# A change to a kernel

A Trainium2 kernel in raw Bass. Each change is traced through the code before it is run; then its result is given, and at the end why.

## The inputs

From the reference program:

~~~python
D_MODEL = 2048
BATCH = 1
SEQ = 256
DEPTH = 1
DEC_BATCH = 8
DEC_SEQ = 4
PAST_LEN = 256
PAGE_SIZE = 128
RW_HEADS = 16
RW_HEAD = 64
RW_WIDTH = RW_HEADS * RW_HEAD
D_DECAY_LORA = 96
D_AAA_LORA = 96
D_GATE_LORA = 128
RW_COLS = 3 * RW_WIDTH + D_DECAY_LORA + D_AAA_LORA + D_GATE_LORA
GN_EPS = 64e-5
ATT_HEADS = 8
KV_HEADS = 2
HEAD_DIM = 128
ATT_WIDTH = ATT_HEADS * HEAD_DIM
KV_WIDTH = KV_HEADS * HEAD_DIM
IDX_HEADS = 16
IDX_DIM = 64
IDX_W_SCALE = (IDX_HEADS * IDX_DIM) ** -0.5
TOPK_MAX = 256
Q_BLOCK = 128
ROPE_THETA = 10000.0
ATT_COLS = ATT_WIDTH + 2 * KV_WIDTH + IDX_HEADS * IDX_DIM + IDX_DIM + IDX_HEADS
GATE_COLS = 2 * D_MODEL
IN_COLS = RW_COLS + ATT_COLS + GATE_COLS
D_FF = 5632
CONV_W = 3
RMS_EPS = 1e-6
kernel_name = "rwkv7_dsa_gated_hybrid_step"
~~~

The reference program's inputs, by name, type and shape:

~~~text
x_prompt: float32 [1, 256, 2048]
x_sample: float32 [8, 4, 2048]
cache_k: float32 [1, 20, 128, 2, 128]
cache_v: float32 [1, 20, 128, 2, 128]
cache_kidx: float32 [1, 20, 128, 64]
state_wkv: float32 [1, 8, 16, 64, 64]
state_shift: float32 [1, 8, 3392]
state_conv: float32 [1, 8, 2, 5632]
page_table: int32 [8, 2]
norm1: float32 [1, 2048]
w_in: float32 [1, 2048, 10128]
rw_mu: float32 [1, 3392]
rw_w0: float32 [1, 1024]
rw_w2: float32 [1, 96, 1024]
rw_a0: float32 [1, 1024]
rw_a2: float32 [1, 96, 1024]
rw_g2: float32 [1, 128, 1024]
rw_k_k: float32 [1, 1024]
rw_k_a: float32 [1, 1024]
rw_r_k: float32 [1, 1024]
rw_lnx_w: float32 [1, 1024]
rw_lnx_b: float32 [1, 1024]
p_rw: float32 [1, 1024, 2048]
p_att: float32 [1, 1024, 2048]
w_o: float32 [1, 2048, 2048]
norm2: float32 [1, 2048]
w_up: float32 [1, 2048, 11264]
conv_w: float32 [1, 3, 5632]
conv_b: float32 [1, 5632]
w_down: float32 [1, 5632, 2048]
norm_f: float32 [2048]
~~~

## The kernel

This version passes the check below. Parts that the changes do not touch are left out, as marked.

~~~python
from contextlib import ExitStack
import numpy as np
import concourse.bass as bass
from concourse import mybir
F32 = mybir.dt.float32
F32R = mybir.dt.float32r
I32 = mybir.dt.int32
ALU = mybir.AluOpType
ACT = mybir.ActivationFunctionType
AX = mybir.AxisListType
P = 128
D_MODEL = 2048
SEQ = 256
DB, DS = 8, 4
NS = DB * DS
N = SEQ + NS
PAST = 256
PAGE = 128
HEADS_RW, HD = 16, 64
RW_WIDTH = HEADS_RW * HD
# ... lines 21 to 23 left out
AH, KVH, HDIM = 8, 2, 128
# ... lines 25 to 32 left out
KT = D_MODEL // P
FT = D_FF // P
RW_T = 27
ATT_T = 21
PAIRS = RW_WIDTH // P
E = 1 + SEQ + DB * (1 + DS)
TE = E - 1
T_LW, T_LA, T_LG = 24, 25, 26
T_Q, T_K, T_V, T_QI, T_KI = 27, 35, 37, 39, 47
FIRST_COLS = 24
# ... lines 43 to 45 left out
KEYS_S = PAST + DS
N_POOL = 20
BIGNEG = -1e30
MARK = -3e38
DK = 11
DU = FT // DK
# ... lines 52 to 54 left out
U_GATE = U_IN + RW_T + ATT_T
U_P = U_GATE + 2 * KT
U_O = U_P + KT
U_UP = U_O + KT
U_DOWN = U_UP + 2 * FT
def constants():
# ... lines 61 to 124 left out
    ks = np.arange(KEYS_S)
    a["causal_s"] = np.where(ks[None, :] <= PAST + (i % DS)[:, None], 0.0, BIGNEG)
# ... lines 127 to 129 left out
        ata[kx] = (o, v.shape[1])
        o += v.shape[1]
    return main, at, att, ata
MAIN_C, MAIN_AT, ATT_C, ATT_AT = constants()
ROPE_TILES = [T_KI] + [T_QI + i for i in range(8)] + [T_K, T_K + 1] + [T_Q + i for i in range(8)]
ATT_STEPS = [("sample", 0), (0, 0), (0, 1), (1, 0), (1, 1), ("sample", 1)]
# ... lines 136 to 142 stand in the diff
        self.eng, self.sem, self.n, self.base = eng, sem, 0, 0
    def mark(self, ins):
        ins.then_inc(self.sem, 1)
        self.n += 1
    def sync(self):
        self.eng.wait_ge(self.sem, self.base + self.n)
# ... lines 149 to 151 left out
    def repeat(self, count, per, body, first=0):
        start = self.base + self.n
        with self.eng.Fori(first, count) as i:
            self.base, self.n = i * per + (start - first * per), 0
            body(i)
            assert self.n == per, (self.n, per)
        self.base, self.n = start + (count - first) * per, 0
def rows_of(x):
    return x.rearrange("o p f -> (o p) f")
def step(x):
    return x.rearrange("p o f -> p (o f)")
# ... lines 163 to 168 left out
def build(nc, a, o):
# ... lines 170 to 173 left out
    def region(offset):
        def take(name, shape, dt=F32):
            t = nc.alloc_sbuf_tensor_at(name, shape, dt, offset=take.at)
            take.at += size_of(shape)
            assert take.at <= end, (name, take.at - end)
            return t
        take.at = offset
        return take
    m = region(start)
    MC = m("main_consts", [P, MAIN_C.shape[1]])
    PRM_ALL = m("pair_params_all", [P, PAIRS, NPRM])
    LMU = m("lora_mu", [P, 3])
    NORMS = m("norm_gains", [P, 3, KT])
    CONVP = m("conv_params", [P, FT, 4])
    PTAB = m("page_table", [1, 2 * DB], I32)
    WRAW = m("w_raw", [P, 2, KT, P])
    WHI = m("w_hi", [P, 2, KT, P], F32R)
    WLO = m("w_lo", [P, 2, KT, P], F32R)
    xn_at = m.at
    XN = m("x_split", [P, 2, KT, N], F32R)
    big = m.at
    m = region(big)
    XRAW = m("x_raw", [P, KT, N])
    SQ = m("squares", [P, 2, N])
    RSTD = m("rstd", [P, N])
    m = region(big)
    COLS = m("cols", [P, RW_T + ATT_T, E])
# ... lines 201 to 204 left out
    KC = m("k_cache", [P, 4, KVH, PAST])
    VC = m("v_cache", [P, 4, 2, KVH * HDIM])
# ... lines 207 to 210 left out
    QIS = m("qi_sample", [P, DB, 8, DS])
# ... lines 212 to 219 left out
    RELU = m("relu", [P, 2, 2 * SEQ + 16])
# ... lines 221 to 223 left out
    VTOK = m("v_tok", [P, 2, KVH * HDIM])
    m = region(big + (4 * (RW_T + 8) * E + 31) // 32 * 32)
    GATES = m("gates", [P, 2 * KT, N])
    r0 = m.at
    m = region(r0)
# ... lines 229 to 236 left out
    m = region(r0)
    PEXP = m("decay_exp", [P, 3, N])
    m = region(r0)
# ... lines 240 to 245 left out
    m = region(r0)
# ... lines 247 to 250 left out
    m = region(r_end)
# ... lines 252 to 268 left out
    TS = m("t_inv_s", [NS, 2, NS])
    L2S = m("l2_s", [NS, 2, NS])
    SPR = m("state_prod", [P, 2, NS])
    RS = m("rhs_s", [NS, P])
    US = m("u_s", [NS, P])
    PRM = m("pair_params", [P, NPRM])
# ... lines 275 to 280 stand in the diff
    HSQ = m("h_squares", [P, 2, N])
    HRSTD = m("h_rstd", [P, N])
    m = region(big)
    XF = m("act_split", [P, 2, FT, N], F32R)
    CPREV = m("conv_prev", [P, FT, 2 * DB])
    COUT = m("conv_out", [P, FT, 2 + 2 * DB])
    GX = m("gate_ext", [P, 2, GE])
    CV = m("conv", [P, 2, 2, CE])
    m = region(xn_at)
    H2 = m("h2", [P, KT, N])
    YO = m("y_out", [P, KT, N])
    m = region(big + size_of([P, 2 * FT, N]))
    FSQ = m("f_squares", [P, 2, N])
    FRSTD = m("f_rstd", [P, N])
    def cst(name, rows=P):
        off, w = MAIN_AT[name]
        return MC[0:rows, off:off + w]
# ... lines 298 to 300 left out
    ident, mean_ones, head_ones = cst("ident"), cst("mean_ones"), cst("head_ones")
# ... lines 302 to 308 left out
    with ExitStack() as ctx:
        BK = [ctx.enter_context(nc.psum_tensor(f"bank{i}", [P, 512], F32)) for i in range(8)]
        sems = {}
        def sem(name):
            if name not in sems:
                sems[name] = ctx.enter_context(nc.semaphore(name))
            return sems[name]
        block = ctx.enter_context(nc.Block())
        mm, tr = nc.tensor.matmul, nc.tensor.transpose
        actv = nc.scalar.activation
        V = nc.vector
        FORI_UP, FORI_P = FT // 2, KT // 4
        colsv = COLS[:].rearrange("p (g j) e -> p g j e", j=4)
        rwv = COLS[:, 0:24, :].rearrange("p (j h) e -> p j h e", j=3)
# ... lines 323 to 330 stand in the diff
                    sp.wait_ge(sem("w_split"), n - 1)
                dst = WRAW[:, slot, 0:kt, :].rearrange("p k c -> p (k c)")
                sp.dma_start(dst, src).then_inc(sem(f"w_in{slot}"), 16)
            def section(name, u0, count, per, kt=KT):
                src = a[name].rearrange("(g j) p f -> g j p f", j=per)
                def body(g):
                    for j in range(per):
                        one = src[g, j] if isinstance(g, int) else rows_of(src[bass.ds(g, 1), j])
                        load(g * per + (u0 + j), j % 2, one, kt)
                if u0 == 0:
                    body(0)
                with sp.Fori(1 if u0 == 0 else 0, count // per) as g:
# ... lines 343 to 345 left out
            section("w_p", U_P, KT, 4)
            section("w_o", U_O, KT, 4)
            section("w_up", U_UP, 2 * FT, 4)
            section("w_down", U_DOWN, KT * DU, 8, DK)
            sp.wait_ge(sem("att_out"), 16 * 4)
            sp.wait_ge(sem("sout_done"), 16 * PAIRS)
            sp.wait_ge(sem("stout_done"), 32 * PAIRS)
            sp.wait_ge(sem("out_done"), 16 * 5)
        def settle(eng):
            eng.wait_ge(sem("x_split"), 4)
# ... lines 356 to 359 left out
        def n_ge2(n):
            return not isinstance(n, int) or n >= 2
        def split_lo(eng, n, slot, kt=KT):
            eng.wait_ge(sem("w_hi"), n + 1)
            eng.tensor_tensor(WLO[:, slot, 0:kt], WRAW[:, slot, 0:kt], WHI[:, slot, 0:kt].bitcast(F32),
                             ALU.subtract).then_inc(sem("w_split"), 1)
        def split_hi(act, n, slot, kt=KT):
            act.wait_ge(sem(f"w_in{slot}"), unit_landed(n, slot))
            if n_ge2(n):
                act.wait_ge(sem("unit_done"), n - 1)
            actv(WHI[:, slot, 0:kt], WRAW[:, slot, 0:kt], ACT.Copy).then_inc(sem("w_hi"), 1)
        def unit_landed(n, slot):
# ... lines 372 to 402 stand in the diff
            made = [0]
            def fill(count):
                while count and made[0] < FIRST_COLS * KT:
                    j, k = divmod(made[0], KT)
                    todo = min(count, KT - k)
                    n = FIRST_COLS + j
                    if k == 0:
                        pe.wait_ge(sem("w_split"), n + 1)
                        pe.wait_ge(sem("unit_out"), n - 1)
                    ins = blocks(n, j % 2, range(k, k + todo), BK[j % 2][:, 0:N], XN, k == 0, k + todo == KT)
                    if k + todo == KT:
                        ins.then_inc(sem("unit_done"), 1)
                    made[0] += todo
                    count -= todo
            pe.wait_ge(sem("att_c_in"), 16)
            pe.wait_ge(sem("unit_out"), FIRST_COLS)
            pe.wait_ge(sem("slots"), 1)
            for i, t in enumerate(ROPE_TILES):
# ... lines 421 to 423 left out
                mm(BK[2 + i % 2][:, 0:TE], rot, COLS[:, t, 1:E], start=True, stop=True).then_inc(sem("rot"), 1)
                fill(FILL_ROPE)
            for qt in range(2):
                ins = tr(BK[4][:, qt * P:(qt + 1) * P], COLS[:, T_LW, 1 + qt * P:1 + (qt + 1) * P], ident)
            ins.then_inc(sem("wi_t"), 1)
            mm(BK[5][:, 0:NS], acst("sel_head"), samples(COLS[:, T_LW, 1 + SEQ:E], 5), start=True,
# ... lines 430 to 432 left out
            for c in range(4):
# ... lines 434 to 438 left out
                for b2 in range(2):
                    b = 2 * c + b2
                    for par in range(2):
                        r = slice(64 * par, 64 * par + 64)
# ... lines 443 to 445 left out
                        ins = mm(out[:, PAST:KEYS_S], q, COLS[r, T_KI, SEQ + DS * b:SEQ + DS * b + DS],
# ... lines 447 to 451 left out
            fill(FILL_TOPK_S)
            for n in range(4, 20):
                qt, i = divmod(n - 4, 8)
# ... lines 455 to 468 left out
            def sample_scores(half):
                pe.wait_ge(sem("bias_ready"), 1)
                pe.wait_ge(sem("q_grouped"), half + 1)
                pe.wait_ge(sem("kv_in"), 16 * 32 * (half + 1))
                mm(BK[7][:, 0:KEYS_S], acst("sel_query", NS)[:, half * P:(half + 1) * P], BIASS[:], start=True, stop=False,
                   skip_group_check=True)
                for b in range(4):
                    out = BK[7][32 * b:32 * b + 32]
                    for g in range(KVH):
# ... lines 478 to 480 left out
                        ins = mm(out[:, PAST:KEYS_S], q, COLS[:, T_K + g, c0:c0 + DS], start=False, stop=g == 1,
                                 skip_group_check=True)
# ... lines 483 to 555 left out
            def pair(it):
                pos = [0]
                def fill(count):
                    while count:
# ... lines 560 to 562 left out
                        if k == 0:
                            pe.wait_ge(sem("w_split"), n + 1)
                            pe.wait_ge(sem("unit_out"), n - 1)
                        ins = blocks(n, j % 2, range(k, k + todo), BK[j % 2][:, 0:N], XN, k == 0, k + todo == KT)
                        if k + todo == KT:
                            ins.then_inc(sem("unit_done"), 1)
# ... lines 569 to 572 left out
                pe.wait_ge(sem("pair_done"), v)
# ... lines 574 to 581 left out
                mm(BK[6][:, 0:N], LORA[:, 2, :], COLS[:, T_LG, 0:N], start=True, stop=True).then_inc(sem("g_mm"), 1)
# ... lines 583 to 673 left out
                def rhs_mm(c):
# ... lines 675 to 683 left out
                    for e, h in enumerate(halves):
                        mm(BK[7][h, c * CH:(c + 1) * CH], TOK[:, tt, 2 * P + e * 64:2 * P + e * 64 + 64],
                           MK[:, tt, e, P + 64 * (c % 2):P + 64 * (c % 2) + 64], start=False, stop=False,
                           skip_group_check=True)
# ... lines 688 to 695 left out
                def state_mm(c):
# ... lines 697 to 700 left out
                    for e, h in enumerate(halves):
                        ins = mm(BK[7][h, c * CH:(c + 1) * CH], UU[r, e * 64:e * 64 + 64],
                                 MB[r, tt, e, P + 64 * (c % 2):P + 64 * (c % 2) + 64], start=False, stop=True,
                                 skip_group_check=True)
# ... lines 705 to 717 left out
                mm(BK[2][0:NS, 0:P], SPR[:, 0, :], ident, start=True, stop=False, skip_group_check=True)
                for e in range(2):
                    ins = mm(BK[2][0:NS, e * 64:e * 64 + 64], MKS[:, e, 0:NS], TOKS[:, 2 * P + e * 64:2 * P + e * 64 + 64],
                             start=False, stop=True, skip_group_check=True)
# ... lines 722 to 737 left out
                for e, h in enumerate(halves):
# ... lines 739 to 744 left out
                for e, h in enumerate(halves):
                    mm(BK[7][h, SEQ:N], US[:, e * 64:e * 64 + 64], MBS[:, e, NS:2 * NS], start=True, stop=False,
                       skip_group_check=True)
                    mm(BK[7][h, SEQ:N], TOKS[:, 2 * P + e * 64:2 * P + e * 64 + 64], MKS[:, e, NS:2 * NS], start=False,
                       stop=True, skip_group_check=True)
# ... lines 750 to 762 left out
            with pe.Fori(0, PAIRS) as it:
                pair(it)
            def p_units(g):
                for j in range(4):
                    n = g * 4 + (U_P + j)
                    pe.wait_ge(sem("w_split"), n + 1)
# ... lines 769 to 778 stand in the diff
            def o_units(g):
                for j in range(4):
                    n = g * 4 + (U_O + j)
                    pe.wait_ge(sem("w_split"), n + 1)
# ... lines 783 to 801 stand in the diff
            pe.wait_ge(sem("act_split"), FT)
            pe.wait_ge(sem("up_out"), FT)
            def down_units(g):
                for j in range(2 * DU):
                    n = g * (2 * DU) + (U_DOWN + j)
                    tile, q = divmod(j, DU)
# ... lines 808 to 820 stand in the diff
                                   (LMU, "lora_mu", "lmu_in"), (AC, "att_c", "att_c_in"),
                                   (CONVP, "conv_params", "convp_in")):
# ... lines 823 to 842 stand in the diff
            def in_units(g):
                for j in range(4):
                    n = g * 4 + j
                    act.wait_ge(sem("unit_done"), n + 1)
                    if isinstance(g, int):
                        tile = COLS[:, FIRST_COLS + n, :]
                    else:
                        tile = step(colsv[:, bass.ds(g + FIRST_COLS // 4, 1), j, :])
                    unit_out(tile, j)
                    split_hi(act, n + 2, j % 2)
            def unit_out(tile, j):
                actv(tile[:, 1:1 + SEQ], BK[j % 2][:, 0:SEQ], ACT.Copy)
                actv(samples(tile[:, 1 + SEQ:E], 5), by_request(BK[j % 2][:, SEQ:N]), ACT.Copy).then_inc(sem("unit_out"), 1)
            in_units(0)
            with act.Fori(1, FIRST_COLS // 4) as g:
                in_units(g)
            made = [0, 0]
            def filled(count):
                made[0] = min(made[0] + count, FIRST_COLS * KT)
                while made[1] < made[0] // KT:
                    n = FIRST_COLS + made[1]
                    act.wait_ge(sem("unit_done"), n + 1)
                    unit_out(COLS[:, made[1], :], n % 2)
                    split_hi(act, n + 2, n % 2)
                    made[1] += 1
            filled(FILL_ROPE * len(ROPE_TILES))
            act.wait_ge(sem("roped"), len(ROPE_TILES))
            for g in range(KVH):
                actv(RT[:, g, 0:SEQ], COLS[:, T_V + g, 1:1 + SEQ], ACT.Copy)
                ins = actv(by_request(RT[:, g, SEQ:N]), samples(COLS[:, T_V + g, 1 + SEQ:E], 5), ACT.Copy)
# ... lines 873 to 875 left out
            act.dma_start(o["k"], COLS[:, T_K:T_K + KVH, 0:N]).then_inc(sem("att_out"), 16)
            act.dma_start(o["ki"], COLS[0:ID, T_KI, 0:N]).then_inc(sem("att_out"), 16)
# ... lines 878 to 882 left out
            filled(FILL_TOPK_S)
            for n in range(4, 20):
# ... lines 885 to 892 left out
                filled(FILL_DOTS)
            filled(FILL_TOPK)
            act.wait_ge(sem("v_t"), 1)
            act.wait_ge(sem("bias_ready"), 1)
            actv(VTOK[:].rearrange("p k f -> p (k f)"), BK[4][:], ACT.Copy).then_inc(sem("v_tok"), 1)
# ... lines 898 to 904 left out
            for n, (kind, which) in enumerate(ATT_STEPS):
# ... lines 906 to 920 left out
                if kind == "sample":
                    actv(PRT[:, 0:2 * P], BK[4][:, 0:2 * P], ACT.Copy)
                    actv(PRT[0:DS, 2 * P:3 * P], BK[4][0:DS, 2 * P:3 * P], ACT.Copy).then_inc(sem("p_sb"), 1)
                else:
                    actv(PRT[:, 0:512], BK[4][:], ACT.Copy).then_inc(sem("p_sb"), 1)
# ... lines 926 to 933 left out
                else:
                    actv(COLS[:, T_Q + 4 * which:T_Q + 4 * which + 4, kind * P:(kind + 1) * P],
                         BK[6][:].rearrange("p (r q) -> p r q", r=4), ACT.Copy).then_inc(sem("o_sb"), 1)
# ... lines 937 to 940 left out
            actv(COLS[0:LORA_W, T_LW, 0:N], RKV[0:LORA_W, 0, :], ACT.Tanh)
            actv(COLS[0:LORA_A, T_LA, 0:N], RKV[0:LORA_A, 1, :], ACT.Copy)
            actv(COLS[:, T_LG, 0:N], RKV[:, 2, :], ACT.Tanh, scale=0.5).then_inc(sem("lora_act"), 1)
            act.wait_ge(sem("att_out"), 4 * 16)
            def pair(it):
                v = it + 1
                halves = [slice(0, 64), slice(64, 128)]
                def stream(j):
                    n = it * 4 + (U_GATE + j)
                    act.wait_ge(sem("unit_done"), n + 1)
                    actv(step(gatesv[:, bass.ds(it, 1), j, :]), BK[j % 2][:, 0:N], ACT.Tanh,
                         scale=0.5).then_inc(sem("unit_out"), 1)
                    split_hi(act, n + 2, j % 2)
                act.wait_ge(sem("rkv"), v)
                actv(SQK[:], RKV[:, 1, :], ACT.Square, scale=PRM[:, PR_KK:PR_KK + 1]).then_inc(sem("kk_sq"), 1)
# ... lines 956 to 961 left out
                actv(step(rwv[:, 2, bass.ds(it, 1), 0:N]), BK[6][:, 0:N], ACT.Copy).then_inc(sem("g_sb"), 1)
# ... lines 963 to 969 left out
                actv(TOK[:, 0, :], BK[2][:, 0:3 * P], ACT.Copy)
                actv(TOK[:, 1, :], BK[3][:, 0:3 * P], ACT.Copy)
                actv(TOKS[:], BK[7][0:NS, 0:3 * P], ACT.Copy).then_inc(sem("tok_sb"), 1)
                stream(0)
                def evac(dst, bank, k):
                    act.wait_ge(sem("inv_mm"), v * 8 - 8 + k)
                    actv(dst[:].rearrange("p u f -> p (u f)"), BK[bank][:], ACT.Copy).then_inc(sem("inv_u"), 1)
# ... lines 977 to 984 left out
                for x in range(2):
                    src = BK[3][:, 0:DB * 2 * DS].rearrange("p (b x t) -> p x b t", b=DB, x=2)[:, x]
                    ins = actv(by_request(SPR[:, x, :]), src, ACT.Copy)
                ins.then_inc(sem("s0"), 1)
                act.wait_ge(sem("y_centred"), v)
                actv(YQ[:], YS[:], ACT.Square).then_inc(sem("y_sq"), 1)
                act.wait_ge(sem("y_var_sb"), v)
                actv(YQ[:], YQ[:], ACT.Sqrt).then_inc(sem("y_std"), 1)
# ... lines 993 to 1006 stand in the diff
                for j in range(4):
                    n = g * 4 + (U_P + j)
                    if isinstance(g, int):
                        dst = XM[:, 0, j, :]
                    else:
                        dst = step(xmv[:, 0, bass.ds(g, 1), j, :])
                    act.wait_ge(sem("unit_done"), n + 1)
                    split_hi(act, n + 2, j % 2)
                    act.wait_ge(sem("merge_sum"), g * 4 + (j + 1))
                    actv(dst, MG[:, 2 * (j % 2), :], ACT.Copy, scale=0.5).then_inc(sem("merge_hi"), 1)
# ... lines 1017 to 1035 stand in the diff
            def up_units(g):
                for j in range(2):
                    n = g * 4 + (U_UP + 2 * j)
                    act.wait_ge(sem("unit_done"), n + 1)
                    if not (isinstance(g, int)):
                        act.wait_ge(sem("conv_used"), g * 2 + (j - 1))
                    actv(GX[:, j, 2:2 + SEQ], BK[0][:, 0:SEQ], ACT.Copy)
                    actv(samples(GX[:, j, 2 + SEQ:GE], 6), by_request(BK[0][:, SEQ:N]), ACT.Copy).then_inc(sem("gate_out"), 1)
                    split_hi(act, n + 2, 0)
                    act.wait_ge(sem("conv_done"), g * 2 + (j + 1))
                    actv(CV[:, j, 1, :], CV[:, j, 0, :], ACT.Silu).then_inc(sem("silu"), 1)
                    split_hi(act, n + 3, 1)
                    act.wait_ge(sem("up_out"), g * 2 + (j + 1))
                    dst = XF[:, 0, j, :] if isinstance(g, int) else step(xfv[:, 0, bass.ds(g, 1), j, :])
                    actv(dst, CV[:, j, 0, 0:N], ACT.Copy).then_inc(sem("glu_hi"), 1)
            up_units(0)
            with act.Fori(1, FORI_UP) as g:
                up_units(g)
            act.wait_ge(sem("conv_done"), FT)
            act.dma_start(o["conv"], COUT[:]).then_inc(sem("out_done"), 16)
# ... lines 1056 to 1105 stand in the diff
            pool.dma_start(SIN[:], a["state_s"][0]).then_inc(sem("sin_in"), 16)
            def pair(it, last):
                v = it + 1
                n = it * 4 + U_GATE
                split_lo(pool, n + 2, 0)
                if not last:
                    pool.wait_ge(sem("g_mm"), v)
                    pool.dma_start(LORA[:], rows3(a["lora"][bass.ds(it + 1, 1)])).then_inc(sem("lora_in"), 16)
                split_lo(pool, n + 3, 1)
                split_lo(pool, n + 4, 0)
                pool.wait_ge(sem("state_s_done"), v)
                dst = a_or(o["wkv_s"], it)
                pool.dma_start(dst, SIN[:]).then_inc(sem("sout_done"), 16)
                pool.wait_ge(sem("state"), v * 5)
                for e, h in enumerate((slice(0, 64), slice(64, 128))):
                    pool.dma_start(a_or(o["wkv_p"], it)[h, :], STT[h, h]).then_inc(sem("stout_done"), 16)
                split_lo(pool, n + 5, 1)
                pool.wait_ge(sem("sout_done"), v * 16)
                if not last:
                    pool.dma_start(SIN[:], rows3(a["state_s"][bass.ds(it + 1, 1)])).then_inc(sem("sin_in"), 16)
                pool.wait_ge(sem("stout_done"), v * 32)
                if not last:
                    pool.tensor_tensor(STT[:], ident, ident, ALU.subtract).then_inc(sem("state"), 1)
            def rows3(x):
                return x.rearrange("o p a b -> (o p) a b")
            def a_or(x, it):
                if isinstance(it, int):
                    return x[it]
                x = x[bass.ds(it, 1)]
                return rows3(x) if len(x.shape) == 4 else rows_of(x)
            with pool.Fori(0, PAIRS - 1) as it:
                pair(it, False)
            pair(PAIRS - 1, True)
        @block.vector
        def _(dve):
            st = Steps(dve, sem("dve_step"))
            dve.wait_ge(sem("norms_in"), 16)
            def norm(k, rstd, src, dst, gain, split):
                dve.wait_ge(sem("norm_sq_used"), KT * (k + 1))
# ... lines 1145 to 1162 stand in the diff
            V.memset(COLS[:, RW_T:, 1 + SEQ:E:5], 0.0)
            dve.wait_ge(sem("shp_in"), 16)
            V.tensor_copy(COLS[:, 0:RW_T, 1 + SEQ:E:5], SHP[:]).then_inc(sem("slots"), 1)
            V.memset(QZ[:].rearrange("p g b h t -> p (g b h t)"), 0.0)
            def in_units(g):
                for j in range(4):
                    split_lo(dve, g * 4 + (j + 2), j % 2)
            in_units(0)
            with dve.Fori(1, FIRST_COLS // 4) as g:
                in_units(g)
            dve.wait_ge(sem("att_c_in"), 16)
            for i, t in enumerate(ROPE_TILES):
                kind = "head" if t < T_V else "idx"
                dve.wait_ge(sem("rot"), i + 1)
                V.tensor_tensor(RT[:, 0, :], BK[2 + i % 2][:, 0:TE], acst("sin_" + kind), ALU.mult).then_inc(sem("rot_used"), 1)
                st.done(V.tensor_tensor(RT[:, 1, :], COLS[:, t, 1:E], acst("cos_" + kind), ALU.mult))
                dve.wait_ge(sem("rot_used"), i + 1)
                st.mark(V.tensor_tensor(COLS[:, t, 0:SEQ], RT[:, 0, 0:SEQ], RT[:, 1, 0:SEQ], ALU.add))
                if T_QI <= t < T_KI:
                    dst = QIS[:, :, t - T_QI, :]
                else:
                    dst = by_request(COLS[:, t, SEQ:N])
                V.tensor_tensor(dst, samples(RT[:, 0, SEQ:TE], 5), samples(RT[:, 1, SEQ:TE], 5),
# ... lines 1186 to 1209 left out
            for n in range(4, 20):
                qt, i = divmod(n - 4, 8)
                dve.wait_ge(sem("relu"), n + 1)
                for par in range(2):
                    src = RELU[:, n % 2, par * SEQ:(par + 1) * SEQ]
                    w = WI[:, qt, 2 * i + par:2 * i + par + 1]
                    base = ACC[:, qt, :] if i or par else acst("causal")[:, qt * SEQ:(qt + 1) * SEQ]
                    ins = V.scalar_tensor_tensor(ACC[:, qt, :], src, w, base, ALU.mult, ALU.add)
# ... lines 1218 to 1265 left out
            V.tensor_copy(SHO[:, :, 1:1 + DB], COLS[:, 0:RW_T, SEQ + 5:E:5]).then_inc(sem("shift_out"), 1)
# ... lines 1267 to 1278 left out
            mix(COLS[:, T_LW:T_LG + 1, :], RKV, LMU).then_inc(sem("lora_mix"), 1)
# ... lines 1280 to 1282 left out
            V.tensor_scalar(PRM_ALL[:, :, PR_A0H], PRM_ALL[:, :, PR_A0H], 0.5, None, ALU.mult).then_inc(sem("pair_done"), 1)
            dve.wait_ge(sem("pair_done"), 1)
            def pair(it):
# ... lines 1286 to 1291 left out
                src = rwv[:, :, bass.ds(it, 1), :].rearrange("p j o e -> p (j o) e")
                mix(src, RKV, PRM).then_inc(sem("rkv"), 1)
# ... lines 1294 to 1321 left out
                V.tensor_tensor(step(rwv[:, 1, bass.ds(it, 1), 0:N]), BK[4][:, 0:N], v_, ALU.mult).then_inc(sem("bonus"), 1)
# ... lines 1323 to 1401 left out
                for e in range(2):
                    for dst, val in ((UM, US[:, e * HD:(e + 1) * HD]), (VM, TOKS[:, 2 * P + e * HD:2 * P + (e + 1) * HD])):
                        ins = V.tensor_tensor(dst[:, e, :].rearrange("p (b f) -> p b f", b=DB), spread(val, 1, [NS, DB, HD]),
# ... lines 1405 to 1422 left out
                V.scalar_tensor_tensor(YS[:], BK[3][:, 0:N], -1.0 / HD, YS[:], ALU.mult, ALU.add).then_inc(sem("y_centred"), 1)
# ... lines 1424 to 1427 left out
                st.done(V.tensor_tensor(YS[:], YS[:], YQ[:], ALU.mult))
                st.done(V.tensor_scalar(YS[:], YS[:], prm(PR_LW), prm(PR_LB), ALU.mult, ALU.add))
                st.done(V.tensor_tensor(YS[:], YS[:], step(rwv[:, 1, bass.ds(it, 1), 0:N]), ALU.add))
                dve.wait_ge(sem("g_sb"), v)
                V.tensor_tensor(step(rwv[:, 0, bass.ds(it, 1), 0:N]), YS[:], step(rwv[:, 2, bass.ds(it, 1), 0:N]),
# ... lines 1433 to 1446 stand in the diff
                    m1 = g * 4 + (j + 1)
                    b, s0 = 2 * (j % 2), 2 * (j % 2)
                    if isinstance(g, int):
                        ga, gb, hi, lo = GATES[:, j, :], GATES[:, KT + j, :], XM[:, 0, j, :], XM[:, 1, j, :]
                    else:
                        ga, gb = step(gatesv[:, bass.ds(g, 1), j, :]), step(gatesv[:, bass.ds(g + KT // 4, 1), j, :])
                        hi, lo = (step(xmv[:, x, bass.ds(g, 1), j, :]) for x in range(2))
                    dve.wait_ge(sem("unit_done"), n + 1)
                    if not (isinstance(g, int) and j < 2):
# ... lines 1456 to 1460 left out
                    split_lo(dve, n + 2, j % 2)
                    dve.wait_ge(sem("merge_hi"), m1)
                    V.scalar_tensor_tensor(lo, MG[:, s0, :], 0.5, hi.bitcast(F32), ALU.mult, ALU.subtract).then_inc(sem("merged"), 1)
            p_units(0)
            with dve.Fori(1, FORI_P) as g:
                p_units(g)
            def o_units(g):
                for j in range(4):
                    n = g * 4 + (U_O + j)
                    t = H[:, j, :] if isinstance(g, int) else step(hv[:, bass.ds(g, 1), j, :])
# ... lines 1471 to 1481 stand in the diff
            dve.wait_ge(sem("convp_in"), 16)
            xfv = XF[:].rearrange("p x (g j) n -> p x g j n", j=2)
            cpv = CPREV[:].rearrange("p (g j) n -> p g j n", j=2)
            cov = COUT[:].rearrange("p (g j) n -> p g j n", j=2)
            cfv = CONVP[:].rearrange("p (g j) n -> p g j n", j=2)
            def up_pair(g, j):
                n = g * 4 + (U_UP + 2 * j)
                p1 = g * 2 + (j + 1)
                if isinstance(g, int):
                    prev, out, cf, hi, lo = CPREV[:, j, :], COUT[:, j, :], CONVP[:, j, :], XF[:, 0, j, :], XF[:, 1, j, :]
                else:
                    prev, out, cf = (step(x[:, bass.ds(g, 1), j, :]) for x in (cpv, cov, cfv))
                    hi, lo = (step(xfv[:, x, bass.ds(g, 1), j, :]) for x in range(2))
# ... lines 1495 to 1504 left out
                split_lo(dve, n + 2, 0)
                dve.wait_ge(sem("silu"), p1)
                dve.wait_ge(sem("unit_done"), n + 2)
# ... lines 1508 to 1511 left out
                split_lo(dve, n + 3, 1)
                dve.wait_ge(sem("glu_hi"), p1)
                V.tensor_tensor(lo, c[:, 0:N], hi.bitcast(F32), ALU.subtract).then_inc(sem("act_split"), 1)
# ... lines 1515 to 1517 left out
            st.repeat(FORI_UP, UP_STEPS, lambda g: (up_pair(g, 0), up_pair(g, 1)), first=1)
            dve.wait_ge(sem("h_back"), 16)
            h2v = H2[:].rearrange("p (g j) n -> p g j n", j=2)
            def down_units(g, count=2 * DU):
                for j in range(2 * DU):
                    n = g * (2 * DU) + (U_DOWN + j)
                    tile, q = divmod(j, DU)
                    if q == DU - 1:
                        dve.wait_ge(sem("unit_done"), n + 1)
                        t = H2[:, 2 * g + tile, :] if isinstance(g, int) else step(h2v[:, bass.ds(g, 1), tile, :])
                        V.tensor_tensor(t, t, BK[tile][:, 0:N], ALU.add).then_inc(sem("down_out"), 1)
                    if j < count:
                        split_lo(dve, n + 2, j % 2, DK)
            with dve.Fori(0, KT // 2 - 1) as g:
                down_units(g)
            down_units(KT // 2 - 1, 2 * DU - 2)
            norm(2, FRSTD, H2, YO, 2, False)
def units(w, tiles=None):
# ... lines 1536 to 1617 left out
~~~

## The check

Each version is built for the chip and then run in the instruction-level simulator with its race detector on. The run must end, and the outputs must be finite and agree with the reference within bounds. A version can fail by a data race, a semaphore race, a deadlock, NaN or inf, wrong values, a read of memory that it has not written, or a refusal by the build. The simulator fills memory that was never written with NaN and refuses most reads of bytes that still belong to an earlier tile.

## Change 1, to the kernel above

~~~diff
--- before.py
+++ after.py
@@ -136,7 +136,7 @@
 PAIR_STEPS = 20
 UP_STEPS = 6
 POOL_LOADS_FROM = 13
-FILL_ROPE, FILL_TOPK_S, FILL_DOTS, FILL_TOPK, FILL_SCORES, FILL_SOFTMAX, FILL_P_T = 4, 24, 2, 64, 8, 8, 10
+FILL_ROPE, FILL_TOPK_S, FILL_DOTS, FILL_TOPK, FILL_SCORES, FILL_SOFTMAX, FILL_P_T = 4,24,2,64,8,8,10
 (PR_MUR, PR_MUK, PR_MUV, PR_A0H, PR_KK, PR_KA, PR_RK, PR_LW, PR_LB, NPRM) = range(10)
 class Steps:
     def __init__(self, eng, sem):
@@ -275,6 +275,8 @@
     PC = m("chunk_decay", [P, NCH + DB])
     m = region(big)
     XM = m("merged_split", [P, 2, KT, N], F32R)
+    m = region(big)
+    HN = m("h_normed", [P, KT, N])
     m = region(r0)
     H = m("h", [P, KT, N])
     MG = m("merge_tmp", [P, 4, N])
@@ -323,8 +325,10 @@
         gatesv = GATES[:].rearrange("p (g j) n -> p g j n", j=4)
         @block.sync
         def _(sp):
-            sp.dma_start(XRAW[:], a["x"]).then_inc(sem("x_in"), 16)
-            sp.dma_start(MC[:], a["main_c"]).then_inc(sem("main_c_in"), 16)
+            for i in range(4):
+                sp.dma_start(XRAW[:, 4 * i:4 * i + 4, :], a["x"][:, 4 * i:4 * i + 4, :]).then_inc(sem(f"x_in{i}"), 16)
+                if i == 0:
+                    sp.dma_start(MC[:], a["main_c"]).then_inc(sem("main_c_in"), 16)
             sp.dma_start(NORMS[:], a["norms"]).then_inc(sem("norms_in"), 16)
             def load(n, slot, src, kt=KT):
                 if not isinstance(n, int) or n >= 2:
@@ -372,31 +376,30 @@
             return (n - slot) * 8 + 16
         @block.tensor
         def _(pe):
-            def norm_sum(k, squares):
-                for t in range(KT):
-                    pe.wait_ge(sem("norm_sq"), KT * k + t + 1)
-                    mm(BK[2][:, 0:N], mean_ones, squares[:, t % 2, :], start=t == 0,
-                       stop=t == KT - 1).then_inc(sem("norm_sq_used"), 1)
-            def blocks(n, slot, ks, out, rhs, first=True, last=True, kt=KT):
+            def norm_sum(k, t, slot, squares):
+                pe.wait_ge(sem("norm_sq"), t + (KT * k + 1))
+                mm(BK[2][:, 0:N], mean_ones, squares[:, slot, :], start=isinstance(t, int) and t == 0, stop=True,
+                   skip_group_check=True).then_inc(sem("norm_sq_used"), 1)
+            def blocks(n, slot, ks, out, rhs, first=True, last=True, k_from=0, split_from=None):
                 for k in ks:
-                    hi, lo, w, wl = rhs[:, 0, k0(k, rhs)], rhs[:, 1, k0(k, rhs)], WHI[:, slot, k], WLO[:, slot, k]
+                    if split_from is not None and k % 4 == 0:
+                        pe.wait_ge(sem("x_split"), split_from + k // 4 + 1)
+                    hi, lo, w, wl = rhs[:, 0, k_from + k], rhs[:, 1, k_from + k], WHI[:, slot, k], WLO[:, slot, k]
                     mm(out, wl, hi, start=first and k == ks[0], stop=False, skip_group_check=True)
                     mm(out, w, lo, start=False, stop=False, skip_group_check=True)
                     ins = mm(out, w, hi, start=False, stop=last and k == ks[-1], skip_group_check=True)
                 return ins
-            koff = [0]
-            def k0(k, rhs):
-                return k + koff[0]
             pe.wait_ge(sem("main_c_in"), 16)
-            norm_sum(0, SQ)
-            pe.wait_ge(sem("x_split"), 4)
+            for t in range(KT):
+                norm_sum(0, t, t % 2, SQ)
             def in_units(g):
                 for j in range(4):
                     n = g * 4 + j
                     pe.wait_ge(sem("w_split"), n + 1)
                     if n_ge2(n):
                         pe.wait_ge(sem("unit_out"), n - 1)
-                    blocks(n, j % 2, range(KT), BK[j % 2][:, 0:N], XN).then_inc(sem("unit_done"), 1)
+                    blocks(n, j % 2, range(KT), BK[j % 2][:, 0:N], XN,
+                           split_from=0 if isinstance(g, int) and j == 0 else None).then_inc(sem("unit_done"), 1)
             in_units(0)
             with pe.Fori(1, FIRST_COLS // 4) as g:
                 in_units(g)
@@ -769,10 +772,14 @@
                     if not (isinstance(g, int) and j < 2):
                         pe.wait_ge(sem("p_out"), g * 4 + (j - 1))
                     b = 2 * (j % 2)
-                    blocks(n, j % 2, range(0, 8), BK[b][:, 0:N], XN)
-                    blocks(n, j % 2, range(8, 16), BK[b + 1][:, 0:N], XN).then_inc(sem("unit_done"), 1)
+                    if isinstance(g, int) and j == 0:
+                        pe.wait_ge(sem("o_split"), 1)
+                    blocks(n, j % 2, range(8, 16), BK[b + 1][:, 0:N], XN)
+                    if isinstance(g, int) and j == 0:
+                        pe.wait_ge(sem("o_split"), 2)
+                    blocks(n, j % 2, range(0, 8), BK[b][:, 0:N], XN).then_inc(sem("unit_done"), 1)
             pe.wait_ge(sem("unit_out"), U_P)
-            pe.wait_ge(sem("o_split"), 4)
+            pe.wait_ge(sem("y_centred"), PAIRS)
             p_units(0)
             with pe.Fori(1, FORI_P) as g:
                 p_units(g)
@@ -783,19 +790,21 @@
                     if not (isinstance(g, int) and j < 2):
                         pe.wait_ge(sem("h_sum"), g * 4 + (j - 1))
                     blocks(n, j % 2, range(KT), BK[j % 2][:, 0:N], XM).then_inc(sem("unit_done"), 1)
+                    if not (isinstance(g, int) and j == 0):
+                        norm_sum(1, g * 4 + (j - 1), (j - 1) % 2, HSQ)
             pe.wait_ge(sem("merged"), KT)
             o_units(0)
             with pe.Fori(1, FORI_P) as g:
                 o_units(g)
-            norm_sum(1, HSQ)
-            pe.wait_ge(sem("x_split"), 8)
+            norm_sum(1, KT - 1, (KT - 1) % 2, HSQ)
             def up_units(g):
                 for j in range(4):
                     n = g * 4 + (U_UP + j)
                     pe.wait_ge(sem("w_split"), n + 1)
                     if not (isinstance(g, int) and j < 2):
                         pe.wait_ge(sem("up_out" if j % 2 else "gate_out"), g * 2 + (j // 2))
-                    blocks(n, j % 2, range(KT), BK[j % 2][:, 0:N], XN).then_inc(sem("unit_done"), 1)
+                    blocks(n, j % 2, range(KT), BK[j % 2][:, 0:N], XN,
+                           split_from=4 if isinstance(g, int) and j == 0 else None).then_inc(sem("unit_done"), 1)
             up_units(0)
             with pe.Fori(1, FORI_UP) as g:
                 up_units(g)
@@ -808,13 +817,14 @@
                     pe.wait_ge(sem("w_split"), n + 1)
                     if q == 0 and not isinstance(g, int):
                         pe.wait_ge(sem("down_out"), g * 2 + (tile - 1))
-                    koff[0] = q * DK
-                    blocks(n, j % 2, range(DK), BK[tile][:, 0:N], XF, q == 0, q == DU - 1).then_inc(sem("unit_done"), 1)
-                koff[0] = 0
+                    blocks(n, j % 2, range(DK), BK[tile][:, 0:N], XF, q == 0, q == DU - 1,
+                           k_from=q * DK).then_inc(sem("unit_done"), 1)
+                    if q == 1 and not (isinstance(g, int) and tile == 0):
+                        norm_sum(2, g * 2 + (tile - 1), (tile - 1) % 2, FSQ)
             down_units(0)
             with pe.Fori(1, KT // 2) as g:
                 down_units(g)
-            norm_sum(2, FSQ)
+            norm_sum(2, KT - 1, (KT - 1) % 2, FSQ)
         @block.scalar
         def _(act):
             for dst, src, name in ((SHP, "shift_prev", "shp_in"), (PRM_ALL, "pair_params", "prm_in"),
@@ -823,20 +833,24 @@
                 if dst is not SHP and dst is not AC:
                     act.dma_start(dst[:], a[src]).then_inc(sem(name), 16)
             for t in range(KT):
-                act.wait_ge(sem("x_in"), 16)
+                if t % 4 == 0:
+                    act.wait_ge(sem(f"x_in{t // 4}"), 16)
                 if t >= 2:
                     act.wait_ge(sem("norm_sq_used"), t - 1)
                 actv(SQ[:, t % 2, :], XRAW[:, t, :], ACT.Square).then_inc(sem("norm_sq"), 1)
-            def norm_tail(k, rstd, tiles, split):
+            def norm_root(k, rstd):
                 act.wait_ge(sem("norm_ms"), k + 1)
                 actv(rstd[:], rstd[:], ACT.Sqrt).then_inc(sem("norm_rms"), 1)
-                if split:
-                    for i in range(4):
-                        act.wait_ge(sem("normed"), 4 * k + i + 1)
-                        actv(XN[:, 0, 4 * i:4 * i + 4, :], tiles[:, 4 * i:4 * i + 4, :], ACT.Copy).then_inc(sem("x_hi"), 1)
+            def norm_hi(k, tiles, i):
+                act.wait_ge(sem("normed"), 4 * k + i + 1)
+                actv(XN[:, 0, 4 * i:4 * i + 4, :], tiles[:, 4 * i:4 * i + 4, :], ACT.Copy).then_inc(sem("x_hi"), 1)
+            norm_root(0, RSTD)
             split_hi(act, 0, 0)
+            norm_hi(0, XRAW, 0)
+            norm_hi(0, XRAW, 1)
             split_hi(act, 1, 1)
-            norm_tail(0, RSTD, XRAW, True)
+            norm_hi(0, XRAW, 2)
+            norm_hi(0, XRAW, 3)
             act.wait_ge(sem("x_split"), 4)
             act.dma_start(SHP[:], a["shift_prev"]).then_inc(sem("shp_in"), 16)
             act.dma_start(AC[:], a["att_c"]).then_inc(sem("att_c_in"), 16)
@@ -993,14 +1007,14 @@
                 stream(3)
             with act.Fori(0, PAIRS) as it:
                 pair(it)
+            act.wait_ge(sem("unit_done"), U_P)
+            actv(XN[:, 0, 8:16, :], COLS[:, T_Q:T_Q + 8, 0:N], ACT.Copy).then_inc(sem("o_hi"), 1)
             act.wait_ge(sem("pair_done"), 1 + PAIRS)
+            actv(XN[:, 0, 0:8, :], COLS[:, 0:8, 0:N], ACT.Copy).then_inc(sem("o_hi"), 1)
             act.wait_ge(sem("sout_done"), 16 * PAIRS)
             act.wait_ge(sem("stout_done"), 32 * PAIRS)
             act.dma_start(H[:], a["x"]).then_inc(sem("h_in"), 16)
-            act.wait_ge(sem("pair_done"), 1 + PAIRS)
-            actv(XN[:, 0, 0:8, :], COLS[:, 0:8, 0:N], ACT.Copy).then_inc(sem("o_hi"), 1)
-            actv(XN[:, 0, 8:16, :], COLS[:, T_Q:T_Q + 8, 0:N], ACT.Copy).then_inc(sem("o_hi"), 1)
-            act.wait_ge(sem("o_split"), 4)
+            act.wait_ge(sem("o_split"), 2)
             xmv = XM[:].rearrange("p x (g j) n -> p x g j n", j=4)
             hv = H[:].rearrange("p (g j) n -> p g j n", j=4)
             def p_units(g):
@@ -1017,19 +1031,23 @@
             p_units(0)
             with act.Fori(1, FORI_P) as g:
                 p_units(g)
+            def square(k, t, src, dst):
+                if not (isinstance(t, int) and t < 2):
+                    act.wait_ge(sem("norm_sq_used"), t + (KT * k - 1))
+                actv(dst, src, ACT.Square).then_inc(sem("norm_sq"), 1)
             def o_units(g):
                 for j in range(4):
                     split_hi(act, g * 4 + (U_O + j + 2), j % 2)
+                    act.wait_ge(sem("h_sum"), g * 4 + (j + 1))
+                    square(1, g * 4 + j, H[:, j, :] if isinstance(g, int) else step(hv[:, bass.ds(g, 1), j, :]), HSQ[:, j % 2, :])
             o_units(0)
             with act.Fori(1, FORI_P) as g:
                 o_units(g)
             act.wait_ge(sem("h_sum"), KT)
             act.dma_start(h_spill, H[:].rearrange("p k n -> p (k n)")).then_inc(sem("h_spilled"), 16)
-            for t in range(KT):
-                if t >= 2:
-                    act.wait_ge(sem("norm_sq_used"), KT + t - 1)
-                actv(HSQ[:, t % 2, :], H[:, t, :], ACT.Square).then_inc(sem("norm_sq"), 1)
-            norm_tail(1, HRSTD, H, True)
+            norm_root(1, HRSTD)
+            for i in range(4):
+                norm_hi(1, HN, i)
             act.wait_ge(sem("x_split"), 8)
             act.dma_start(CPREV[:], a["conv_prev"]).then_inc(sem("cprev_in"), 16)
             xfv = XF[:].rearrange("p x (g j) n -> p x g j n", j=2)
@@ -1056,50 +1074,54 @@
             act.wait_ge(sem("h_spilled"), 16)
             act.wait_ge(sem("unit_done"), U_DOWN)
             act.dma_start(H2[:].rearrange("p k n -> p (k n)"), h_spill).then_inc(sem("h_back"), 16)
+            h2v = H2[:].rearrange("p (g j) n -> p g j n", j=2)
             def down_units(g, count=2 * DU):
-                for j in range(count):
-                    split_hi(act, g * (2 * DU) + (U_DOWN + j + 2), j % 2, DK)
-            with act.Fori(0, KT // 2 - 1) as g:
+                for j in range(2 * DU):
+                    tile, q = divmod(j, DU)
+                    if j < count:
+                        split_hi(act, g * (2 * DU) + (U_DOWN + j + 2), j % 2, DK)
+                    if q == DU - 1:
+                        act.wait_ge(sem("down_out"), g * 2 + (tile + 1))
+                        t = H2[:, 2 * g + tile, :] if isinstance(g, int) else step(h2v[:, bass.ds(g, 1), tile, :])
+                        square(2, g * 2 + tile, t, FSQ[:, tile, :])
+            down_units(0)
+            with act.Fori(1, KT // 2 - 1) as g:
                 down_units(g)
             down_units(KT // 2 - 1, 2 * DU - 2)
-            act.wait_ge(sem("down_out"), KT)
-            for t in range(KT):
-                if t >= 2:
-                    act.wait_ge(sem("norm_sq_used"), 2 * KT + t - 1)
-                actv(FSQ[:, t % 2, :], H2[:, t, :], ACT.Square).then_inc(sem("norm_sq"), 1)
-            norm_tail(2, FRSTD, None, False)
+            norm_root(2, FRSTD)
             for i in range(4):
                 act.wait_ge(sem("normed"), 8 + i + 1)
                 act.dma_start(o["y"][:, 4 * i:4 * i + 4, :], YO[:, 4 * i:4 * i + 4, :]).then_inc(sem("out_done"), 16)
         @block.gpsimd
         def _(pool):
             pool.dma_start(PTAB[:], a["page_table"]).then_inc(sem("ptab_in"), 16)
+            split_lo(pool, 0, 0)
+            split_lo(pool, 1, 1)
             pool.wait_ge(sem("ptab_in"), 16)
             pool.wait_ge(sem("x_split"), 4)
-            def load_kv(b):
-                for j in range(2):
-                    i = 2 * b + j
-                    page = pool.value_load(PTAB[0:1, i:i + 1], min_val=0, max_val=N_POOL - 1)
-                    keys = slice(j * PAGE, (j + 1) * PAGE)
-                    for g in range(KVH):
-                        pool.dma_start(KC[:, b % 4, g, keys], rows_of(a["cache_k"][bass.ds(page, 1), g])).then_inc(sem("kv_in"), 16)
-                        pool.dma_start(VC[:, b % 4, j, g * P:(g + 1) * P],
-                                       rows_of(a["cache_v"][bass.ds(page, 1), g])).then_inc(sem("kv_in"), 16)
+            def load_kv(b, j):
+                i = 2 * b + j
+                page = pool.value_load(PTAB[0:1, i:i + 1], min_val=0, max_val=N_POOL - 1)
+                keys = slice(j * PAGE, (j + 1) * PAGE)
+                for g in range(KVH):
+                    pool.dma_start(KC[:, b % 4, g, keys], rows_of(a["cache_k"][bass.ds(page, 1), g])).then_inc(sem("kv_in"), 16)
+                    pool.dma_start(VC[:, b % 4, j, g * P:(g + 1) * P],
+                                   rows_of(a["cache_v"][bass.ds(page, 1), g])).then_inc(sem("kv_in"), 16)
             for b in range(DB):
                 for j in range(2):
                     page = pool.value_load(PTAB[0:1, 2 * b + j:2 * b + j + 1], min_val=0, max_val=N_POOL - 1)
                     for par in range(2):
                         pool.dma_start(KIC[64 * par:64 * par + 64, b, j * PAGE:(j + 1) * PAGE],
                                        rows_of(a["cache_kidx"][bass.ds(page, 1)])).then_inc(sem("ki_in"), 16)
-            for b in range(4):
-                load_kv(b)
+            for i in range(8):
+                load_kv(i // 2, i % 2)
             for n in range(FIRST_COLS + 2, U_GATE + 2):
                 split_lo(pool, n, n % 2)
                 late = n - FIRST_COLS - POOL_LOADS_FROM
-                if late >= 0 and late < 4:
+                if late >= 0 and late < 8:
                     if late == 0:
                         pool.wait_ge(sem("pv"), 1)
-                    load_kv(4 + late)
+                    load_kv(4 + late // 2, late % 2)
             pool.wait_ge(sem("pair_done"), 1)
             pool.memset(STT[:], 0.0).then_inc(sem("state"), 1)
             pool.dma_start(LORA[:], a["lora"][0]).then_inc(sem("lora_in"), 16)
@@ -1145,18 +1167,17 @@
                 V.tensor_scalar(rstd[:], BK[2][:, 0:N], RMS_EPS, None, ALU.add).then_inc(sem("norm_ms"), 1)
                 dve.wait_ge(sem("norm_rms"), k + 1)
                 st.done(V.reciprocal(rstd[:], rstd[:]))
-                for t in range(KT):
-                    ins = V.scalar_tensor_tensor(dst[:, t, :], src[:, t, :], NORMS[:, k, t:t + 1], rstd[:], ALU.mult, ALU.mult)
-                    if t % 4 == 3:
+                for i in range(5):
+                    if i < 4:
+                        for t in range(4 * i, 4 * i + 4):
+                            ins = V.scalar_tensor_tensor(dst[:, t, :], src[:, t, :], NORMS[:, k, t:t + 1], rstd[:],
+                                                         ALU.mult, ALU.mult)
                         ins.then_inc(sem("normed"), 1)
-                if split:
-                    for i in range(4):
-                        q = slice(4 * i, 4 * i + 4)
-                        dve.wait_ge(sem("x_hi"), 4 * k + i + 1)
+                    if split and i:
+                        q = slice(4 * i - 4, 4 * i)
+                        dve.wait_ge(sem("x_hi"), 4 * k + i)
                         V.tensor_tensor(XN[:, 1, q, :], dst[:, q, :], XN[:, 0, q, :].bitcast(F32),
                                         ALU.subtract).then_inc(sem("x_split"), 1)
-            split_lo(dve, 0, 0)
-            split_lo(dve, 1, 1)
             norm(0, RSTD, XRAW, XRAW, 0, True)
             dve.wait_ge(sem("x_split"), 4)
             V.memset(COLS[:, :, 0:1], 0.0)
@@ -1433,14 +1454,13 @@
                                 ALU.mult).then_inc(sem("pair_done"), 1)
             st.repeat(PAIRS, PAIR_STEPS, pair)
             dve.wait_ge(sem("pair_done"), 1 + PAIRS)
-            for i, t in ((0, 0), (1, T_Q)):
+            for i, (x, t) in enumerate(((8, T_Q), (0, 0))):
                 dve.wait_ge(sem("o_hi"), i + 1)
-                V.tensor_tensor(XN[:, 1, 8 * i:8 * i + 8, :], COLS[:, t:t + 8, 0:N], XN[:, 0, 8 * i:8 * i + 8, :].bitcast(F32),
-                                ALU.subtract).then_inc(sem("o_split"), 2)
+                V.tensor_tensor(XN[:, 1, x:x + 8, :], COLS[:, t:t + 8, 0:N], XN[:, 0, x:x + 8, :].bitcast(F32),
+                                ALU.subtract).then_inc(sem("o_split"), 1)
             dve.wait_ge(sem("w_split"), U_P + 2)
             xmv = XM[:].rearrange("p x (g j) n -> p x g j n", j=4)
             hv = H[:].rearrange("p (g j) n -> p g j n", j=4)
-            dve.wait_ge(sem("h_in"), 16)
             def p_units(g):
                 for j in range(4):
                     n = g * 4 + (U_P + j)
@@ -1471,11 +1491,12 @@
                     dve.wait_ge(sem("unit_done"), n + 1)
                     V.tensor_tensor(t, t, BK[j % 2][:, 0:N], ALU.add).then_inc(sem("h_sum"), 1)
                     split_lo(dve, n + 2, j % 2)
+            dve.wait_ge(sem("h_in"), 16)
             o_units(0)
             with dve.Fori(1, FORI_P) as g:
                 o_units(g)
+            norm(1, HRSTD, H, HN, 1, True)
             dve.wait_ge(sem("h_spilled"), 16)
-            norm(1, HRSTD, H, H, 1, True)
             dve.wait_ge(sem("x_split"), 8)
             V.memset(GX[:, :, 0:2], 0.0)
             dve.wait_ge(sem("cprev_in"), 16)
~~~

### Trace

1. The diff, in order.
   - The FILL constants change spacing only. HN is added at `big`.
   - The x load is cut into four DMAs with semaphores `x_in0` to `x_in3`.
   - PE: `norm_sum` takes one tile at a time into BK[2]; `blocks` gains `k_from` and `split_from`.
   - PE `p_units` swaps its halves and waits on `o_split` 1 and 2, plus `y_centred`. `o_units` and `down_units` interleave `norm_sum`.
   - ACT: `norm_root`, `norm_hi` and `square`; `o_hi` moves ahead of the `sout_done` and `stout_done` waits; norm 1 goes through HN; FSQ squares move into `down_units`.
   - Pool: takes `split_lo` 0 and 1; `load_kv` is per page.
   - DVE: `norm` interleaves its split and loses `split_lo` 0 and 1; `o_split` order and counts change; the `h_in` wait moves to before `o_units`; norm 1 precedes the `h_spilled` wait.

2. x load. ACT waits `x_in{t // 4}` at t = 0, 4, 8, 12 before reading those four tiles. DVE reads XRAW only after `norm_sq_used` 16, which follows all the squares. Each semaphore has one DMA. Closed.

3. PE norm sums.
   - For k=1 the first call is g=0, j=1: t=0, slot 0, start True. At g=1, j=0: t=3, slot (-1)%2 = 1. The last is t=15, slot 1, start False. ACT writes `HSQ[:, j % 2]`, so the slots agree.
   - For k=2, g=0 tile=1 gives t=0, slot 0, start True; g=1 tile=0 gives t=1, slot 1; the tail is t=15, slot 1.
   - Does another `start` clear BK[2] midway? `o_units` writes BK[0] and BK[1]; `down_units` writes BK[tile], which is 0 or 1. The Trainium skill states that a first matmul clears only its own bank, and that the last-matmul flag has no effect. The sum survives.
   - `p_units` used BK[2], but PE waits `merged` KT first. Closed.

4. `square`. At t=2, k=1 ACT waits `norm_sq_used` 17, so t=0's matmul has read slot 0. At k=2, t=2 it waits 33. The PE wait for t is `norm_sq` 16k+t+1. There is no cycle: `norm_sum` of t-1 sits after unit j's blocks, and ACT issues split_hi of a later unit before its square. In `down_units`, the square of tile 0 follows `down_out`, which needs unit j=3 done; PE then takes j=4 (q=0) and j=5 (q=1), whose split_hi calls were issued at j=2 and j=3. No deadlock.

5. HN. Its 18432 bytes lie under XM (36864 bytes from `big`). PE's last read of XM precedes the last `unit_done` that DVE waits on in `o_units`. XF then covers HN; ACT and DVE both wait `x_split` 8 before writing XF. H is no longer rewritten, so the spill DMA only reads beside reads, and DVE still waits `h_spilled` before the up phase. Closed.

6. FSQ starts at big+101376, over CPREV (2816 bytes). CPREV is read by DVE in the up phase, and ACT waited `conv_done` FT earlier. FSQ ends at 103680, below COUT at 104192, so the conv store is untouched by it. Closed.

7. Early `o_hi`. `unit_done` U_P means that every gate unit has finished reading XN. T_Q to T_Q+7 end at 35*1188 = 41580, and GATES begin at 41600. `o_split` counts 1 and 2 match the PE waits for tiles 8..15 and 0..7. Both come after DVE's `pair_done` wait. Closed.

8. `h_in` moved. Could DVE's MG writes now meet the pool's outgoing SIN and STT DMAs? DVE's first MG write no longer follows `sout_done`. MG spans r0+18432 to r0+23040; the addresses of SIN and STT are in lines left out. The question stays open, and no finding is taken from it.

9. Pool `split_lo(pool, 0, 0)` and `split_lo(pool, 1, 1)`. The operands are SBUF only, and the pool already runs this instruction on later units, so it is legal. Each waits `w_hi` n+1, then does `then_inc(sem("w_split"), 1)`. DVE still runs units 2 to 25 in `in_units`. Two engines therefore increment `w_split` at the start, where DVE alone did before. Is pool's unit 1 ordered before DVE's unit 2?

10. The chain to DVE's unit 2, by hand.
    - ACT does split_hi(0), so `w_hi`=1; later split_hi(1), so `w_hi`=2.
    - Pool split 0 finishes: `w_split`=1. Pool split 1 may start after `w_hi` 2 and may take any time.
    - PE unit 0 waits `w_split` 1 and `x_split` up to 4, then raises `unit_done` to 1.
    - ACT `in_units(0)`, j=0 waits `unit_done` 1, then runs split_hi(2), which needs `unit_done` 1 and the slot-0 load. That load waits `w_split` n-1 = 1. `w_hi` becomes 3.
    - DVE split_lo(2) waits `w_hi` 3 only, then increments `w_split`.
    
    Nothing in this chain needs pool split 1. DVE's earlier waits printed here (`x_split`, `shp_in`) come from DVE itself and from DMAs, and pool raises nothing else for DVE.

11. The consequence: PE unit 1 waits `pe.wait_ge(sem("w_split"), n + 1)` = 2. That value can be reached by pool 0 + pool 1 or by pool 0 + DVE 2. In the second case PE reads WLO slot 1 before the pool has filled it, and the sync engine's load of unit 3 (wait 2) could overwrite WRAW slot 1 while the pool reads it. The engines are independent, so only a semaphore could order them.

12. Are the other hand-overs of `w_split` covered? DVE 25 to pool 26: PE's fill of unit 24 sits among the rope steps, whose `rot` products DVE consumes after its split 25, though the rope's PE waits are left out. Pool U_P+1 to DVE U_P+2: DVE has `dve.wait_ge(sem("w_split"), U_P + 2)`. The new hand-over from pool 1 to DVE 2 has no such wait; DVE goes from norm 0 and the memsets straight into `split_lo(dve, g * 4 + (j + 2), ...)`.

13. Weighing. The `w_split` hand-over holds in the printed lines on every path, and it comes within the first units. The MG question of step 8 is later and rests on unseen addresses. Timing would usually let the pool finish first, so values may come out right, but the detector judges order. The forecast is a semaphore race on `w_split` at the wait for 2.

Verdict before the run: it fails with a semaphore race (chance of passing: 17 in 100).

### Result

The version failed with a semaphore race.

~~~text
SemaphoreRace: DVE (I-6671) increments semaphore 108:w_split from 2 to 3 and is not ordered after SP (I-157)'s wait for it >= 2, which can be met by Pool (I-5921) (incremented it to 2) and also by this update: on hardware the wait may pass after either.
~~~

## Trying a fix

Steps 9 to 11 found this fault: SP (I-157)'s wait for `w_split` >= 2 counts both Pool splits, while DVE (I-6671) needs only `w_hi` 3. A repair must order that DVE increment after both Pool increments; a DVE wait before `in_units(0)` does so.

~~~diff
--- before.py
+++ after.py
@@ -1186,4 +1186,5 @@
             V.tensor_copy(COLS[:, 0:RW_T, 1 + SEQ:E:5], SHP[:]).then_inc(sem("slots"), 1)
             V.memset(QZ[:].rearrange("p g b h t -> p (g b h t)"), 0.0)
+            dve.wait_ge(sem("w_split"), 2)
             def in_units(g):
                 for j in range(4):
~~~

Before `in_units(0)` only Pool's two splits can raise `w_split`, so reaching 2 proves both finished and orders every DVE increment after them. Pool needs `w_hi` 2, which DVE's completed `norm(0, ...)` permits, so no cycle appears. No count or space changes. The later hand-over already has its `U_P + 2` wait. The unseen SIN and STT addresses beside the earlier MG writes remain the main risk of a second, hidden fault. Chance of passing: 76 in 100.

The patched version passed the check.

The run confirms that the one wait closes the reported race and that no second fault stops this check; the patched version was not run on a chip. The patch cures the fault and keeps the change whole. It gives up only the chance for DVE's unit 2 to be split before Pool's unit 1 is finished. The forecast's risk over SIN and STT rested on left-out addresses. The word "must" in the try is too strict: giving the two splits back to DVE, behind its `norm(0, ...)`, would also have cured this race.

## Why change 1 failed

For a wait for at least a count, an increment that could help to meet the wait without being counted is safe only when it is ordered after the wait or after the increments that the wait counted. Before the change one DVE queue split units 0, 1 and 2, and its order supplied this.

A chip could be harmed: the Trainium skill's page "Trainium Architecture — The Big Picture" says that engines synchronize only through semaphores. Both damages that step 11 lists were open there.

The trace in hindsight. The forecast was right. Steps 10 and 11 decided it, by following `w_hi` 3 and `unit_done` 1 back without meeting Pool's unit 1. Step 11 put PE's wait first; the message names SP's wait, which the step also gives as the load of unit 3.

Step 8 rested on left-out addresses and stayed open. The patched version keeps the moved `h_in` wait, so the check found no fault there; this settles nothing about a chip. Step 12's hand-over from unit 25 to 26 rested partly on left-out PE waits. The patched version passed with no wait added there.

To carry over. When some increments of a counting semaphore move to another engine, check every wait that an increment of the second engine could help to meet without being counted: that increment must be ordered after the wait or after the increments that the wait counts, because program order on one queue no longer supplies that order.
